# A change to a kernel

A Trainium2 kernel in raw Bass. Each change is traced through the code before it is run; then its result is given, and at the end why.

## The inputs

From the reference program:

~~~python
D_MODEL = 1024
BATCH = 1
SEQ = 256
DEPTH = 2
BRANCH_W = D_MODEL // 2
N_BRANCH = 3
SB_HDIM = 64
SB_HEADS = BRANCH_W // SB_HDIM
SB_QBLOCK = 128
MB_HDIM = 64
MB_HEADS = BRANCH_W // MB_HDIM
MB_BLOCK = 256
MB_TOPK = 3
MB_QCHUNK = 16
ROPE_THETA = 500000.0
ROPE_DIM = MB_HDIM // 4
ML_HEADS = 4
ML_HDIM = BRANCH_W // ML_HEADS
ML_CHUNK = 64
CONV_W = 4
N_GROUPS = 4
EXPERTS_PER_GROUP = 8
N_EXPERTS = N_GROUPS * EXPERTS_PER_GROUP
EXPERT_TOPK = 2
D_EXPERT = D_MODEL // 4
RMS_EPS = 1e-6
P_IN = 10 * BRANCH_W + 2 * ML_HEADS + N_BRANCH * D_MODEL
kernel_name = "hybrid_sb_moba_mlstm_hmoe"
_drawn_inputs = setup_inputs
def setup_inputs(seed: int = 0) -> dict:
    key = jax.random.key(seed)
    ks = jax.random.split(key, 20)
    def nrm(k, shape, scale):
        return jax.random.normal(k, shape, jnp.float32) * scale
    x = nrm(ks[0], (BATCH, SEQ, D_MODEL), 1.0)
    start = jax.random.randint(ks[1], (BATCH,), 0, 4096, dtype=jnp.int32)
    positions = (start[:, None] + jnp.arange(SEQ, dtype=jnp.int32)[None, :]).astype(jnp.int32)
    norm1_g = 1.0 + nrm(ks[2], (DEPTH, D_MODEL), 0.02)
    w_in = nrm(ks[3], (DEPTH, D_MODEL, P_IN), D_MODEL ** -0.5)
    qn_g = 1.0 + nrm(ks[4], (DEPTH, MB_HDIM), 0.02)
    kn_g = 1.0 + nrm(ks[5], (DEPTH, MB_HDIM), 0.02)
    conv_w = nrm(ks[6], (DEPTH, CONV_W, 2 * BRANCH_W), CONV_W ** -0.5)
    i_bias = nrm(ks[7], (DEPTH, ML_HEADS), 0.1)
    f_bias = jnp.linspace(3.0, 6.0, ML_HEADS, dtype=jnp.float32)[None, :] + nrm(ks[8], (DEPTH, ML_HEADS), 0.1)
    ml_gate_b = jnp.concatenate([i_bias, f_bias], axis=-1)
    w_branch = nrm(ks[9], (DEPTH, N_BRANCH, BRANCH_W, D_MODEL), BRANCH_W ** -0.5)
    w_out = nrm(ks[10], (DEPTH, D_MODEL, D_MODEL), D_MODEL ** -0.5)
    norm2_g = 1.0 + nrm(ks[11], (DEPTH, D_MODEL), 0.02)
    w_rg = nrm(ks[12], (DEPTH, D_MODEL, N_GROUPS), D_MODEL ** -0.5)
    b_rg = nrm(ks[13], (DEPTH, N_GROUPS), 0.01)
    w_re = nrm(ks[14], (DEPTH, D_MODEL, N_EXPERTS), D_MODEL ** -0.5)
    b_re = nrm(ks[15], (DEPTH, N_EXPERTS), 0.01)
    w1 = nrm(ks[16], (DEPTH, N_EXPERTS, D_MODEL, D_EXPERT), D_MODEL ** -0.5)
    w3 = nrm(ks[17], (DEPTH, N_EXPERTS, D_MODEL, D_EXPERT), D_MODEL ** -0.5)
    w2 = nrm(ks[18], (DEPTH, N_EXPERTS, D_EXPERT, D_MODEL), D_EXPERT ** -0.5)
    return {"x": x, "positions": positions, "norm1_g": norm1_g, "w_in": w_in,
            "qn_g": qn_g, "kn_g": kn_g, "conv_w": conv_w, "ml_gate_b": ml_gate_b,
            "w_branch": w_branch, "w_out": w_out, "norm2_g": norm2_g,
            "w_rg": w_rg, "b_rg": b_rg, "w_re": w_re, "b_re": b_re,
            "w1": w1, "w3": w3, "w2": w2}
def setup_inputs(seed=0):
    import zlib
    import numpy as np
    out = dict(_drawn_inputs(seed))
    spreads = {}
    factors = {'qn_g': 3.537, 'kn_g': 6.375, 'b_rg': 8.0, 'b_re': 6.714}
    for name, (base, spread) in spreads.items():
        noise = np.random.default_rng([zlib.crc32(name.encode()), seed]).standard_normal(out[name].shape)
        drawn = base * np.exp(spread * noise) if base else spread * noise
        out[name] = jnp.asarray(drawn.astype(out[name].dtype))
    for name, factor in factors.items():
        out[name] = (out[name] * factor).astype(out[name].dtype)
    return out
~~~

## The kernel

This version passes the check below. Parts that the changes do not touch are left out, as marked.

~~~python
from contextlib import ExitStack
import numpy as np
import concourse.bass as bass
from concourse import mybir
ALU = mybir.AluOpType
ACT = mybir.ActivationFunctionType
AX = mybir.AxisListType
F32 = mybir.dt.float32
# ... lines 9 to 14 stand in the diff
NT = SEQ // P
NK = D // P
# ... lines 17 to 20 left out
ML_HEADS = 4
# ... lines 22 to 25 left out
NEG = -1e30
NG, NE, FE = 4, 32, D // 4
NR = NG + NE
EPG = NE // NG
CHUNK = 512
# ... lines 31 to 34 left out
BATCH = 8
HALF = BATCH // 2
BATCHES = NE // BATCH
PAIRS = NE // 2
# ... lines 39 to 45 stand in the diff
EXP_LN, SILU = "natural_log_exp_and_others", "silu_and_others"
# ... lines 47 to 57 left out
def bc(ap, axis, count):
    shape = list(ap.shape)
    shape.insert(axis, count)
    return ap.unsqueeze(axis).broadcast_to(shape)
class Chain:
    def __init__(self, eng, sem):
        self.eng, self.sem, self.n = eng, sem, 0
    def mark(self, ins):
        self.n += 1
        ins.then_inc(self.sem, 1)
        return self.n
    def until(self, n):
        self.eng.wait_ge(self.sem, n)
    def after(self, ins):
        self.until(self.mark(ins))
# ... lines 73 to 87 left out
class Region:
    def __init__(self, nc, at, end):
        self.nc, self.at, self.end = nc, at, end
    def sb(self, name, shape, dt=F32):
        tile = self.nc.alloc_sbuf_tensor_at(name, shape, dt, offset=self.at)
        self.at += -(-int(np.prod(shape[1:])) * (2 if dt == BF16 else 4) // 32) * 32
        assert self.at <= self.end, (name, self.at, self.end)
        return tile
    def part(self, size):
        self.at += size
        assert self.at <= self.end, (self.at, self.end)
        return Region(self.nc, self.at - size, self.at)
    def again(self):
        return Region(self.nc, self.at, self.end)
def tensors(nc, ctx):
# ... lines 103 to 106 left out
    end = nc.sbuf_usable_end // 32 * 32
# ... lines 108 to 113 stand in the diff
    t.eps, t.junk = sb("eps", [P, 1]), sb("junk", [P, 1])
    t.fold, t.index, t.index_i = sb("fold", [P, SLOTS]), sb("index", [P, NE]), sb("index_i", [P, NE], I32)
    t.slot_no = sb("slot_no", [P, SLOTS])
    t.in_group, t.in_group_i = sb("index_in_group", [P, NE]), sb("index_in_group_i", [P, NE], I32)
# ... lines 118 to 121 left out
    t.sq = sb("sum_sq", [P, NT, 3])
    t.msum = sb("sum_sq_both", [P, NT])
    t.wr, t.br = sb("w_router", [P, NK, NR]), sb("b_router", [P, NR])
    t.tri_bf, t.ones_bf = sb("tri_strict_bf", [P, P], BF16), sb("ones_bf", [P, P], BF16)
# ... lines 126 to 128 left out
    t.ring_a = sb("weight_ring", [P, MIX_RING, UNIT])
# ... lines 130 to 132 left out
    sb = one.again().sb
# ... lines 134 to 140 left out
    sb = one_b.sb
    units_one = sb("units_over_attention", [P, 4, UNIT])
    t.act1, t.u = sb("silu_h1", [P, 2, SLOTS]), sb("h3_weighted", [P, 2, SLOTS])
# ... lines 144 to 153 stand in the diff
    r = two.again()
    t.aT = [r.sb(f"xnT_{n}", [P, NK, SEQ], F32R) for n in ("high", "low")]
# ... lines 156 to 161 left out
    once_selT = r.again().sb("unit_over_selectT", [P, UNIT])
# ... lines 163 to 165 left out
    once_XT1 = r.again().sb("unit_over_XT1", [P, UNIT])
    XT1 = r.sb("XT1", [P, NK, BATCH * SLOTS])
    t.wif, t.ifT = r.again().sb("w_if", [P, NK, SLOTS]), Region(nc, r.at + 1024, two.end).sb("if_by_feature", [P, SEQ])
    units_gate = r.sb("unit_over_gates", [P, UNIT])
# ... lines 170 to 182 stand in the diff
    t.ring_a_at, t.split_at = [10, 11, 6, 8], 12
    three = whole.again()
    t.slot_i = three.again().sb("slot_no_i", [P, SLOTS], I32)
    sb = three.again().sb
    t.ta, t.tb, t.tw = sb("attn_a", [P, 4, 384]), sb("attn_b", [P, 4, 384]), sb("attn_w", [P, 4, 384])
    t.convw, t.convr = sb("conv_w", [P, 4 * 2 * NC]), sb("conv_rows", [4 * 2 * NC, P])
    sb = spare.sb
# ... lines 190 to 198 left out
    sb = r.sb
    t.xT = three.again().sb("xT_router", [P, NK, SEQ])
    t.XT = [sb("XT0", [P, NK, BATCH * SLOTS]), XT1]
    sel_at = r.at
    t.sel, t.selw = sb("select", [P, NT, BATCH, 2, SLOTS], F32R), sb("select_weighted", [P, NT, BATCH, SLOTS])
# ... lines 204 to 207 left out
    t.ps_a = ctx.enter_context(nc.psum_tensor("ps_a", [P, 4, 512], F32))
# ... lines 209 to 214 stand in the diff
    return t
def mixer_unit(sp, t, d, l, u, sem):
    kind, c = STREAM[u // 2]
    h = u % 2
    if kind == "in":
        src = d.w_in[l].rearrange("(k p) n -> p k n", p=P)[:, 4 * h:4 * h + 4, c:c + CHUNK]
    elif kind == "branch":
# ... lines 222 to 228 stand in the diff
def setup(nc, t, d):
    E = t.expert_sems
    squared, rs_ready, ach = E("next_sum_sq"), E("next_rstd"), E("next_act_chain")
    xs_ready = E("next_x_scaled")
    constants, pos_in, x_in = t.constants, t.pos_in, t.x_in
    FILLED, NUMBERED, MASKED = 8, 11, 16
# ... lines 235 to 244 stand in the diff
        for buf, v in fills:
            nc.gpsimd.memset(buf[:, :], v).then_inc(constants, 1)
        nc.gpsimd.iota(t.index_i[:, :], pattern=[[1, NE]], base=0, channel_multiplier=0).then_inc(constants, 1)
        nc.gpsimd.iota(t.slot_i[:, :], pattern=[[1, SLOTS]], base=1, channel_multiplier=0).then_inc(constants, 1)
        nc.gpsimd.iota(t.in_group_i[:, :], pattern=[[0, NG], [1, EPG]], base=0, channel_multiplier=0).then_inc(constants, 1)
        pool.wait_ge(constants, FILLED)
        for buf, cmp, row, part, fill in [
# ... lines 252 to 255 left out
                (t.neg_mask, ALU.is_ge, -1, 1, NEG)]:
            nc.gpsimd.affine_select(out=buf[:, :], in_=buf[:, :], compare_op=cmp, fill=fill, base=0,
# ... lines 258 to 264 stand in the diff
        ch = Chain(act, ach)
        nc.scalar.preload_act_table_set(EXP_LN)
        for tt in range(NT):
            act.wait_ge(x_in[tt], 16)
            nc.scalar.activation(t.xs[:, tt, :], t.x[:, tt, :], ACT.Square,
                                 accum_out=t.msum[:, tt:tt + 1]).then_inc(squared, 1)
# ... lines 271 to 275 left out
        for tt in range(NT):
            nc.scalar.activation(t.xs[:, tt, CHUNK:], t.x[:, tt, CHUNK:], ACT.Copy,
                                 scale=t.rs[:, tt:tt + 1]).then_inc(ach, 1)
    def run_vector(dve):
# ... lines 280 to 284 left out
        for to, ints in ((t.in_group, t.in_group_i), (t.index, t.index_i), (t.slot_no, t.slot_i)):
            v.tensor_copy(to[:, :], ints[:, :])
        dve.wait_ge(rs_ready, 1)
        for tt in range(NT):
            v.tensor_scalar(t.xs[:, tt, 0:CHUNK], t.x[:, tt, 0:CHUNK], t.rs[:, tt:tt + 1], None,
                            ALU.mult).then_inc(xs_ready, 1)
        dve.wait_ge(constants, MASKED)
# ... lines 292 to 298 stand in the diff
    ch.after(v.tensor_copy(t.pos[:, :], t.pos_i[:, :]))
    ch.after(v.tensor_tensor(t.ang[:, :, :], bc(t.pos[:, :], 2, ROT), bc(t.freq[:, :], 1, NT), ALU.mult))
# ... lines 301 to 308 left out
        ch.after(v.scalar_tensor_tensor(out=t.ang[:, :, :], in0=t.turn[:, :, :], scalar=-c,
                                        in1=t.ang[:, :, :], op0=ALU.mult, op1=ALU.add))
    ch.after(v.tensor_scalar(t.turn[:, :, :], t.ang[:, :, :], np.pi / 2, -two_pi, ALU.is_gt, ALU.mult))
    ch.after(v.scalar_tensor_tensor(out=t.turn[:, :, :], in0=t.ang[:, :, :], scalar=np.pi / 2,
                                    in1=t.turn[:, :, :], op0=ALU.add, op1=ALU.add))
# ... lines 314 to 316 left out
def layer(nc, t, d, l):
    S = t.mixer_sems
    last_layer = l == DEPTH - 1
# ... lines 320 to 350 left out
    ang_ready, trig_ready = S("angles_ready"), S("trig_ready")
    dch, ach = S("dve_chain"), S("act_chain")
# ... lines 353 to 363 stand in the diff
    unit_used, y_first = S("unit_used"), S("y_first_half")
    sel_ready, selw_ready = S("select_ready"), S("weighted_ready")
# ... lines 366 to 385 stand in the diff
    banks, gathers = 0, 0
# ... lines 387 to 414 left out
    for p in range(PAIRS):
        last = p == PAIRS - 1
# ... lines 417 to 428 left out
        if last:
# ... lines 430 to 442 stand in the diff
    outputs(PAIRS - 1)
# ... lines 444 to 454 left out
    def place_of(n):
        return ONCE_UNITS.index(n) if n in ONCE_UNITS else ONCE + turn[n] % RING
    def unit_buf(n):
        return t.once[ONCE_UNITS.index(n)] if n in ONCE_UNITS else t.ring[turn[n] % RING]
    def load_unit(sp, n):
        kind, e = order[n]
        src = {"w1": d.w1, "w3": d.w3, "w2": d.w2}[kind][l, e].rearrange("(p k) n -> p (k n)", p=P)
        sp.dma_start(unit_buf(n), src).then_inc(unit_in[place_of(n)], 16)
    def arrived(eng, n):
        eng.wait_ge(unit_in[place_of(n)], 16 * (1 if n in ONCE_UNITS else turn[n] // RING + 1))
    def mixer_begins(eng, of):
        eng.wait_ge(t.mixer_cleared, of * len(t.mixer_sems.runs()))
# ... lines 467 to 475 stand in the diff
        def split_last(u):
            sp.wait_ge(lo_ready, 2 * (u + 1))
        def units_ahead(u):
# ... lines 479 to 494 left out
            elif u == MIX_UNITS - 1:
# ... lines 496 to 513 left out
                for i in range(12, RING):
                    sp.wait_ge(part_used, MIX_PARTS - SPLITS + 2 * ((i - 12) // 2 + 1))
# ... lines 516 to 521 stand in the diff
                for src, dst in [
# ... lines 523 to 560 left out
        if not last_layer:
            mixer_begins(sp, l + 1)
            load_gain1(sp, t, d, l + 1)
            for u in range(MIX_RING):
                for at in (t.ring_a_at[u], t.split_at)[:1 if u else 2]:
                    sp.wait_ge(unit_used, max(c for n, c in enumerate(used) if place_of(n) == ONCE + at))
                mixer_unit(sp, t, d, l + 1, u, t.ahead[u])
        else:
# ... lines 569 to 579 stand in the diff
# ... lines 580 to 582 left out
        pool.wait_ge(xhi, NK)
        pool.wait_ge(xn_split, NK)
# ... lines 585 to 595 left out
        if not last_layer:
            pool.wait_ge(rows_given, 4)
# ... lines 598 to 603 stand in the diff
        mm, tr = nc.tensor.matmul, nc.tensor.transpose
# ... lines 605 to 775 left out
        def branch(b, halves=(0, 1)):
# ... lines 777 to 818 left out
        def idle_work(count):
            for _ in range(count):
                mm(ps_y[:, 0, 0:P], t.ident[:, :], t.ones[:, :], start=True, stop=True)
# ... lines 822 to 824 left out
        for b in range(2):
# ... lines 826 to 829 left out
            last.then_inc(x_tr, 1)
        for q in range(2, PARTS):
            last = out_tile(q)
# ... lines 833 to 839 stand in the diff
# ... lines 840 to 843 left out
# ... lines 844 to 850 stand in the diff
# ... lines 851 to 853 left out
# ... lines 854 to 877 stand in the diff
# ... lines 878 to 895 left out
        def first_rows():
            for tt in range(NT):
# ... lines 898 to 903 stand in the diff
# ... lines 904 to 909 left out
        def hidden(e, n):
# ... lines 911 to 917 left out
            for w in range(2):
# ... lines 919 to 922 left out
                for i in range(2):
                    for c in range(TILES):
                        ins = mm(ps_h[c * SLOTS:(c + 1) * SLOTS, w * FE:(w + 1) * FE], xT[:, 2 * c + i, slots],
                                 unit[:, 2 * c + i, :], start=w == 0 and i == 0, stop=i == 1,
                                 skip_group_check=True)
                        if i == 1:
                            ins.then_inc(unit_used, 1)
        def outputs(p, n):
# ... lines 931 to 934 left out
# ... lines 935 to 940 stand in the diff
                        c = 2 * e + j
                        w2 = unit_buf(n + e)[:, j * D + n2 * 512:j * D + (n2 + 1) * 512]
                        mm(ps_y[c * SLOTS:(c + 1) * SLOTS, n2, :], t.hid[p % 2][:, e, j, :], w2, start=True,
                           stop=True, skip_group_check=True).then_inc(done, 1)
# ... lines 945 to 947 left out
        with pe.Fori(0, rounds) as r:
            for what, arg in steps:
# ... lines 950 to 953 left out
                elif what == "first":
                    bank = first_step_bank(arg)
                    if arg == 0:
# ... lines 957 to 962 stand in the diff
                    kind, k = STEPS[i]
                    if uses:
                        pe.wait_ge(taken, uses)
# ... lines 966 to 974 left out
                    last.then_inc(given, 1)
# ... lines 976 to 991 stand in the diff
                            last.then_inc(s_done, 1)
                elif what == "hT":
                    e, uses = arg
                    pe.wait_ge(h_copied, e + 1)
                    if uses:
                        pe.wait_ge(taken, uses)
# ... lines 998 to 1011 left out
    def run_scalar(act):
        ch = Chain(act, ach)
        A = nc.scalar.activation
# ... lines 1015 to 1145 left out
        for half in range(2):
            split(2)
            act.wait_ge(merged, 5 + half)
            A(aT[0][:, 4 * half:4 * half + 4, :], gates[:, NC + 4 * half:NC + 4 * half + 4, :],
              ACT.Copy).then_inc(merged_hi, 1)
        split(8)
        def rstd(tt, summed, done):
            act.wait_ge(summed, tt + 1)
# ... lines 1154 to 1163 stand in the diff
            return b.rearrange("p (k q) -> p k q", k=NK)
# ... lines 1165 to 1175 stand in the diff
            act.wait_ge(rs_ready, tt + 1)
            act.wait_ge(xg_ready[tt], parts)
# ... lines 1178 to 1198 stand in the diff
            for k in range(6):
# ... lines 1200 to 1206 left out
        with act.Fori(0, rounds) as r:
            for what, arg in steps:
# ... lines 1209 to 1238 left out
                elif what == "hT":
# ... lines 1240 to 1243 left out
                    A(t.act1[:, :, :], ps_x[:, 0:2 * SLOTS].rearrange("p (j s) -> p j s", j=2),
                      ACT.Silu).then_inc(silu_h, 1)
                elif what == "y":
                    p, n = arg
                    for n2 in range(2):
                        act.wait_ge(*((y_first, TILES * (p + 1)), (unit_used, used[n]))[n2])
                        if p:
# ... lines 1251 to 1273 stand in the diff
        ch = Chain(dve, dch)
# ... lines 1275 to 1379 left out
        split(12)
# ... lines 1381 to 1386 stand in the diff
        for q in range(2):
            dve.wait_ge(mb_sq, q + 1)
            v.tensor_reduce(hss[:, q, :], xs[:, q, :].rearrange("p (h n) -> p h n", n=HD), AX.X,
                            ALU.add).then_inc(mb_ss, 1)
# ... lines 1391 to 1414 left out
        def merge(b, half):
# ... lines 1416 to 1422 left out
            ins = v.tensor_tensor(gb, ps, gb, ALU.mult)
            if b:
                ch.after(ins)
                ins = v.tensor_tensor(g0, g0, gb, ALU.add)
# ... lines 1427 to 1431 left out
        ch.after(v.scalar_tensor_tensor(out=ta[:, :, :], in0=psA[:, :, 0:384], scalar=float(ML_HD) ** -0.5,
                                        in1=ta[:, :, :], op0=ALU.mult, op1=ALU.mult))
# ... lines 1434 to 1464 left out
        def sum_squares(tt, squared, count, done):
            dve.wait_ge(squared, count)
            v.tensor_tensor(t.msum[:, tt:tt + 1], t.sq[:, tt, 0:1], t.sq[:, tt, 1:2], ALU.add).then_inc(done, 1)
        def low(tt):
            dve.wait_ge(xn_hi_done, tt + 1)
            v.scalar_tensor_tensor(out=t.xn_lo[tt][:, :], in0=t.xg[tt][:, :], scalar=t.rs[:, tt:tt + 1],
                                   in1=t.xn_hi[tt][:, :].bitcast(F32), op0=ALU.mult,
                                   op1=ALU.subtract).then_inc(xn_lo_done, 1)
        def logits_out(tt):
            dve.wait_ge(logits_done, tt + 1)
# ... lines 1475 to 1480 stand in the diff
        dve.wait_ge(out_parts, 1)
        add_out(0, out[1][:, 0, :], slice(CHUNK, D))
        group_x(0, slice(CHUNK, D), 2)
# ... lines 1484 to 1542 stand in the diff
            "p (t e) -> p t e", t=NT), scalar=1.0, in1=t.A[:, :, :], op0=ALU.add, op1=ALU.mult))
# ... lines 1544 to 1555 left out
        def first_rows():
            for k in (6, 7):
                dve.wait_ge(rows_given, k // 2 + 1)
                ins = v.tensor_scalar(t.XT[0][:, k, :], first_bank(k), t.g2K[:, k:k + 1], None, ALU.mult)
# ... lines 1560 to 1575 stand in the diff
        ch.after(v.tensor_tensor(t.w1[:, :, :], t.w1[:, :, :], t.ohg[:, :, :], ALU.mult))
# ... lines 1577 to 1585 left out
        with dve.Fori(0, rounds) as r:
            for what, arg in steps:
# ... lines 1588 to 1595 left out
                elif what == "hT":
# ... lines 1597 to 1610 left out
                    dve.wait_ge(hid_ready, e + 1)
                elif what == "y":
                    p, _ = arg
                    for n2 in range(2):
                        dve.wait_ge(yhi_done, 2 * p + n2 + 1)
# ... lines 1616 to 1628 stand in the diff
                dve.wait_ge(go_dve, 1)
                dve.sem_clear(go_dve)
                select(0, 0)
# ... lines 1632 to 1646 stand in the diff
                                ALU.mult).then_inc(xs_ready, 1)
    return run_sync, run_gpsimd, run_tensor, run_scalar, run_vector
def build_program(nc, d):
    with ExitStack() as ctx:
        t = tensors(nc, ctx)
        stages = [setup(nc, t, d)] + [layer(nc, t, d, l) for l in range(DEPTH)]
        with nc.Block(no_gpsimd_drain=True) as block:
            @block.sync
            def _(sp):
# ... lines 1656 to 1698 left out
~~~

## The check

Each version is built for the chip and then run in the instruction-level simulator with its race detector on. The run must end, and the outputs must be finite and agree with the reference within bounds. A version can fail by a data race, a semaphore race, a deadlock, NaN or inf, wrong values, a read of memory that it has not written, or a refusal by the build. The simulator fills memory that was never written with NaN and refuses most reads of bytes that still belong to an earlier tile.

## Change 1, to the kernel above

~~~diff
--- before.py
+++ after.py
@@ -9,6 +9,7 @@
 F32R = mybir.dt.float32r
 BF16 = mybir.dt.bfloat16
 I32 = mybir.dt.int32
+U32 = mybir.dt.uint32
 P = 128
 SEQ, D = 256, 1024
 DEPTH = 2
@@ -39,7 +40,7 @@
 UNIT = 2048
 PART = UNIT // 2
 SPLITS = 6
-ONCE_UNITS = (4, 5, 9)
+ONCE_UNITS = (4, 5, 3, 21)
 MIX_RING = 4
 PARTS = 4
 TILES = P // SLOTS
@@ -108,6 +109,7 @@
     ctx.enter_context(nc.sbuf_tensor("arena", [P, (end - base) // 4], F32))
     whole = Region(nc, base, end)
     sb = whole.sb
+    once_x = whole.again().sb("unit_over_x", [P, UNIT])
     t.x = sb("x_res", [P, NT, D])
     t.ident, t.trineg, t.tri = (sb(n, [P, P]) for n in ("ident", "trineg", "tri"))
     t.neg_mask, t.ones, t.negones = (sb(n, [P, P]) for n in ("neg_mask", "ones", "negones"))
@@ -144,10 +146,9 @@
     t.lg = sb("logits", [P, NT, NR])
     t.gmax, t.gsum, t.gkmin = (sb(n, [P, NT]) for n in ("group_max", "group_sum", "group_key_min"))
     t.gexp, t.ohg, t.keyg = (sb(n, [P, NT, NG]) for n in ("group_exp", "group_pick", "group_key"))
-    t.m1, t.m2, t.kmin, t.er, t.w1, t.w2 = (sb(n, [P, NT, NG]) for n in (
-        "first_max", "second_max", "key_min", "max_ratio", "first_w", "second_w"))
-    t.em, t.key, t.oh1, t.oh2 = (sb(n, [P, NT, NE]) for n in (
-        "expert_rest", "expert_key", "first_pick", "second_pick"))
+    t.er, t.w1, t.w2 = (sb(n, [P, NT, NG]) for n in ("max_ratio", "first_w", "second_w"))
+    t.oh1, t.oh2 = (sb(n, [P, NT, NE]) for n in ("first_pick", "second_pick"))
+    t.tops, t.top_at = sb("top_logits", [P, NT, NG, EPG]), sb("top_places", [P, NT, NG, EPG], U32)
     t.A = sb("assigned", [P, NT, NE], BF16)
     t.most = sb("most_tokens", [P, 2])
     two = whole.part(73728)
@@ -170,13 +171,12 @@
     t.xs = r.again().sb("scaled_x", [P, NT, D])
     once_y = r.again().sb("unit_over_y", [P, UNIT])
     t.yhi, t.ylo = r.sb("y_hi", [P, D], F32R), r.sb("y_lo", [P, D], F32R)
-    t.ylo_sink = Region(nc, r.at - 4 * D, two.end).sb("squares_of_last_quarter", [P, CHUNK])
     spare = r.again()
     xn_first.append(r.sb("xn_first_lo", [P, D], F32R))
     t.xn_hi, t.xn_lo = ([first, second] for first, second in zip(xn_first, xn_second))
     units_split = split_buffers.sb("units_over_splits", [P, 6, UNIT])
     one_, split_ = ([b[:, i, :] for i in range(n)] for b, n in ((units_one, 4), (units_split, 6)))
-    t.once = [once_y[:, :], once_XT1[:, :], once_selT[:, :]]
+    t.once = [once_y[:, :], once_XT1[:, :], once_selT[:, :], once_x[:, :]]
     t.ring = [one_[0], one_[2], one_[1], one_[3], units_branch[:, 0, :], units_branch[:, 1, :], t.ring_a[:, 2, :],
               units_gate[:, :], t.ring_a[:, 3, :], units_branch[:, 2, :], t.ring_a[:, 0, :], t.ring_a[:, 1, :]]
     t.ring += [split_[i] for i in (0, 3, 1, 4, 2, 5)]
@@ -209,6 +209,7 @@
     t.ps_b = ctx.enter_context(nc.psum_tensor("ps_b", [P, 4, 512], F32))
     t.mixer_sems, t.expert_sems, t.lasting_sems = (Sems(nc, ctx) for _ in range(3))
     L = t.lasting_sems
+    t.first_part = L("first_part_in")
     t.ahead, t.gain_in = [L(f"mixer_units_ahead{i}") for i in range(MIX_RING)], L("gain1_in")
     t.constants, t.pos_in, t.x_in = L("constants"), L("positions_loaded"), [L(f"x_tile{i}") for i in range(NT)]
     t.mixer_cleared, t.experts_cleared = L("mixer_sems_cleared"), L("expert_sems_cleared")
@@ -222,7 +223,12 @@
         src = d.w_branch[l, c].rearrange("(c p) n -> p c n", p=P)[:, :, h * CHUNK:(h + 1) * CHUNK]
     else:
         src = d.w_out[l].rearrange("(j p) n -> p j n", p=P)[:, 4 * h:4 * h + 4, c * CHUNK:(c + 1) * CHUNK]
-    sp.dma_start(t.ring_a[:, u % MIX_RING, :].rearrange("p (k n) -> p k n", k=4), src).then_inc(sem, 16)
+    to = t.ring_a[:, u % MIX_RING, :].rearrange("p (k n) -> p k n", k=4)
+    if u == 0:
+        sp.dma_start(to[:, 0:2, :], src[:, 0:2, :]).then_inc(t.first_part, 16)
+        sp.dma_start(to[:, 2:4, :], src[:, 2:4, :]).then_inc(sem, 16)
+    else:
+        sp.dma_start(to, src).then_inc(sem, 16)
 def load_gain1(sp, t, d, l):
     sp.dma_start(t.gain1[:, :], d.norm1_g[l].rearrange("(k p) -> p k", p=P),
                  allow_slow_non_contiguous=True).then_inc(t.gain_in, 16)
@@ -235,10 +241,11 @@
     def run_sync(sp):
         for tt in range(NT):
             sp.dma_start(t.x[:, tt, :], d.x[0, tt * P:(tt + 1) * P, :]).then_inc(x_in[tt], 16)
+        mixer_unit(sp, t, d, 0, 0, t.ahead[0])
+        load_gain1(sp, t, d, 0)
+        for u in range(1, MIX_RING):
+            mixer_unit(sp, t, d, 0, u, t.ahead[u])
         sp.dma_start(t.pos_i[:, :], d.positions[0].rearrange("(t p) -> p t", p=P), allow_slow_non_contiguous=True).then_inc(pos_in, 16)
-        load_gain1(sp, t, d, 0)
-        for u in range(MIX_RING):
-            mixer_unit(sp, t, d, 0, u, t.ahead[u])
     def run_gpsimd(pool):
         fills = [(t.ones, 1.0), (t.eps, EPS), (t.ident, 0.0), (t.trineg, -1.0), (t.tri, 1.0), (t.tri_strict, 1.0),
                  (t.neg_mask, 0.0), (t.negones, -1.0)]
@@ -258,7 +265,7 @@
                                     pattern=[[row, P]], channel_multiplier=part).then_inc(constants, 1)
     def run_tensor(pe):
         pe.wait_ge(constants, 1)
-        for _ in range(10):
+        for _ in range(16):
             nc.tensor.matmul(t.ps_a[:, 0, 0:P], t.ones[:, :], t.ones[:, :], start=True, stop=True)
         pe.wait_ge(constants, MASKED)
     def run_scalar(act):
@@ -292,7 +299,6 @@
         v.tensor_copy(t.tri_bf[:, :], t.tri_strict[:, :])
         v.tensor_copy(t.ones_bf[:, :], t.ones[:, :])
         v.tensor_reduce(t.fold[:, :], t.ident[:, :].rearrange("p (c s) -> p s c", c=TILES), AX.X, ALU.add)
-        dve.wait_ge(pos_in, 16)
     return run_sync, run_gpsimd, run_tensor, run_scalar, run_vector
 def angles(nc, dve, t, chain):
     ch, v = chain, nc.vector
@@ -353,11 +359,10 @@
     router_in, wr_ready = S("router_loads"), S("router_scaled")
     out_parts, if_T = S("out_parts"), S("if_T_copied")
     xg_ready = [S("x_grouped_first"), S("x_grouped_second")]
-    x_tr, xT_first, xT_second = S("x_transposed"), S("xT_first_half"), S("xT_second_half")
+    x_tr, xT_act, xT_dve = S("x_transposed"), S("xT_by_scalar"), S("xT_by_vector")
     sq_done, msum_ready, rs_ready = S("sum_sq_done"), S("sum_sq_both"), S("rstd_ready")
-    xT_third, xT_last = S("xT_third_quarter"), S("xT_last_quarter")
-    logits_done, gexp_in, gexp_done, er_in, er_done, picked, counted = (S(n) for n in (
-        "logits_done", "group_exp_in", "group_exp_done", "ratio_in", "ratio_done", "picked", "counted"))
+    logits_done, exps_in, exps_done, picked, counted = (S(n) for n in (
+        "logits_done", "exps_in", "exps_done", "picked", "counted"))
     S = t.expert_sems
     xn_hi_done, xn_lo_done, rounds_ready = S("xn_high_done"), S("xn_low_done"), S("rounds_ready")
     unit_in = [S(f"unit_in{i}") for i in range(len(t.once) + len(t.ring))]
@@ -366,20 +371,21 @@
     rows_given, rows_act, rows_dve = S("first_rows_given"), S("first_rows_act"), S("first_rows_dve")
     first_given, first_taken, given, taken = S("first_given"), S("first_taken"), S("bank_given"), S("bank_taken")
     h_copied, silu_h, hid_ready = S("h_copied"), S("silu_h_done"), S("hid_ready")
-    yhi_done, ylo_done, s_done, s_last, x_added = (S(n) for n in (
-        "y_high_done", "y_low_done", "scattered", "last_scattered", "x_added"))
+    yhi_done, ylo_done, s_done, s_last, x_out = (S(n) for n in (
+        "y_high_done", "y_low_done", "scattered", "last_scattered", "x_out"))
+    x_in_sums, counts_read = S("x_in_sums"), S("counts_read")
     esq_done, esum_ready, next_rs = S("next_sum_sq"), S("next_sum_sq_both"), S("next_rstd")
     xs_ready, next_chain = S("next_x_scaled"), S("next_act_chain")
     round_over, stored = S("round_over"), S("stored")
     round_chain, again_chain = S("round_dve_chain"), S("again_dve_chain")
     go_pe, go_act, go_dve = S("go_on_pe"), S("go_on_act"), S("go_on_dve")
     of_a_round = [unit_used, y_first, sel_ready, selw_ready, rows_given, rows_act, rows_dve, first_given, first_taken,
-                  given, taken, h_copied, silu_h, hid_ready, yhi_done, ylo_done, s_done, s_last, x_added, round_over,
+                  given, taken, h_copied, silu_h, hid_ready, yhi_done, ylo_done, s_done, s_last, round_over,
                   round_chain, again_chain, *unit_in]
     psP, psA = t.ps_a, t.ps_b
     ps_h, ps_x, ps_y = t.ps_b[:, 0, :], t.ps_b[:, 1, :], t.ps_b[:, 2:4, :]
     logits = [psA[:, tt, 0:NR] for tt in range(NT)]
-    counts = psP[:, 3, :]
+    counts = psA[:, 3, :]
     SMALLS = 8
     ROUTER = 6
     order, used, steps = [], [], []
@@ -430,13 +436,13 @@
             outputs(p - 1)
         if p == 0:
             steps.extend((("first", 1), ("first", 2)))
-        elif p == 1:
-            steps.append(("first_selT", 0))
         if p:
             gather()
             if not last:
                 steps.append(("scatter", p - 1))
         hidden_T(2 * p + 1)
+        if p == 0:
+            steps.append(("first_selT", 0))
         if last:
             steps.append(("scatter", p - 1))
         select_next()
@@ -467,9 +473,9 @@
     def experts_begin(eng):
         eng.wait_ge(t.experts_cleared, (l + 1) * len(t.expert_sems.runs()))
     def first_step_bank(i):
-        return psP[:, (0, 1, 3)[i], :]
+        return psA[:, (2, 3, 2)[i], :]
     def first_bank(k):
-        return psP[:, k // 2, k % 2 * 256:(k % 2 + 1) * 256]
+        return psA[:, k // 2, k % 2 * 256:(k % 2 + 1) * 256]
     def run_sync(sp):
         def after_branch(b):
             sp.wait_ge(part_used, PARTS * (FIRST_BRANCH + b + 1))
@@ -516,6 +522,11 @@
                     if i == RING - 2:
                         load_unit(sp, ONCE_UNITS[2])
                     load_unit(sp, ring_units[i])
+                sp.wait_ge(x_in_sums, 1)
+                sp.wait_ge(xg_ready[0], 2)
+                sp.wait_ge(xg_ready[1], 3)
+                sp.wait_ge(sq_done, 5)
+                load_unit(sp, ONCE_UNITS[3])
         for u in range(MIX_RING, MIX_UNITS):
             if u == MIX_RING + 2:
                 sp.wait_ge(begun, 2)
@@ -569,11 +580,11 @@
             for n in range(2):
                 for tt in range(NT):
                     c = slice(n * CHUNK, (n + 1) * CHUNK)
-                    sp.wait_ge(x_added, 2 * n + tt + 1)
+                    sp.wait_ge(x_out, 2 * n + tt + 1)
                     sp.dma_start(d.out[0, tt * P:(tt + 1) * P, c], t.x[:, tt, c]).then_inc(stored, 16)
             sp.wait_ge(stored, 64)
     def run_gpsimd(pool):
-        pool.wait_ge(t.ahead[0], 16 * (l + 1))
+        pool.wait_ge(t.first_part, 16 * (l + 1))
         nc.gpsimd.tensor_copy(mix_buf(whi, 0), mix_raw(0)).then_inc(begun, 1)
         if l:
             pool.wait_ge(xs_ready, NT)
@@ -598,6 +609,7 @@
             pool.wait_ge(rows_act, 3)
             pool.wait_ge(selw_ready, NT)
             pool.wait_ge(unit_in[PLACES - 1], 16)
+            pool.wait_ge(unit_in[place_of(ONCE_UNITS[3])], 16)
             for run in t.mixer_sems.runs():
                 nc.gpsimd.sem_clear(run).then_inc(t.mixer_cleared, 1)
     def run_tensor(pe):
@@ -833,7 +845,7 @@
         last.then_inc(out_parts, 1)
         third_quarter(0)
         last_quarter(0).then_inc(part_used, 1)
-        pe.wait_ge(xT_first, 2)
+        pe.wait_ge(xT_act, 2)
         pe.wait_ge(wr_ready, 1)
         for tt in range(NT):
             for k in range(4):
@@ -844,7 +856,7 @@
         transposed(psA[:, 2, :], 0, 4, 4)
         third_quarter(2)
         last_quarter(2).then_inc(part_used, 1)
-        pe.wait_ge(xT_second, 1)
+        pe.wait_ge(xT_dve, 1)
         for k in range(4, NK):
             last = router(k, 0)
         last.then_inc(logits_done, 1)
@@ -854,24 +866,27 @@
         transposed(psA[:, 3, :], 1, 4, 2)
         pe.wait_ge(xm_added, 4)
         transposed(psA[:, 2, :], 1, 6, 2)
-        pe.wait_ge(xT_third, 1)
+        pe.wait_ge(xT_act, 3)
         for k in (4, 5):
             router(k, 1)
-        pe.wait_ge(xT_last, 1)
+        pe.wait_ge(xT_dve, 2)
         for k in (6, 7):
             last = router(k, 1)
         last.then_inc(logits_done, 1)
-        idle_work(12)
+        def x_to_sums(tt, n2):
+            return mm(psP[:, 2 * tt + n2, :], t.ident[:, :], t.x[:, tt, n2 * CHUNK:(n2 + 1) * CHUNK], start=True,
+                      stop=False, skip_group_check=True)
         experts_begin(pe)
+        x_to_sums(0, 0); x_to_sums(0, 1); x_to_sums(1, 0)
         pe.wait_ge(picked, 1)
         mm(counts[:, 0:2 * NE], t.tri_bf[:, :], t.A[:, :, :].rearrange("p t e -> p (t e)"), start=True, stop=True,
            skip_group_check=True)
         mm(counts[:, NE:2 * NE], t.ones_bf[:, :], t.A[:, 0, :], start=False, stop=True,
            skip_group_check=True).then_inc(counted, 1)
         for tt in range(NT):
-            last = mm(ps_x[:, 0:NE], t.ones_bf[:, :], t.A[:, tt, :], start=tt == 0, stop=tt == NT - 1)
+            last = mm(counts[:, 2 * NE:3 * NE], t.ones_bf[:, :], t.A[:, tt, :], start=tt == 0, stop=tt == NT - 1)
         last.then_inc(counted, 1)
-        idle_work(2)
+        x_to_sums(1, 1).then_inc(x_in_sums, 1)
         def rows(bank, q):
             for i in range(2):
                 k = 2 * q + i
@@ -898,6 +913,8 @@
                 pe.wait_ge(sel_ready, tt + 1)
                 pe.wait_ge(xn_hi_done, tt + 1)
                 for k in range(NK):
+                    if tt == 0 and k == NK - 2:
+                        pe.wait_ge(counts_read, 1)
                     features = slice(k * P, (k + 1) * P)
                     mm(first_bank(k), t.xn_hi[tt][:, features], t.sel[:, tt, :, 0, :], start=tt == 0 and k % 2 == 0,
                        stop=False, skip_group_check=True)
@@ -935,6 +952,8 @@
             pe.wait_ge(hid_ready, 2 * p + 2)
             if p:
                 pe.wait_ge(ylo_done, 2 * p)
+            else:
+                pe.wait_ge(first_taken, 3)
             for n2, done in enumerate((y_first, unit_used)):
                 for e in range(2):
                     for j in range(2):
@@ -957,6 +976,7 @@
                         pe.wait_ge(selw_ready, NT)
                     else:
                         pe.wait_ge(sel_ready, 2 * NT)
+                        pe.wait_ge(first_taken, 1)
                     (select_T(bank, arg - 1) if arg else slot_weights(bank)).then_inc(first_given, 1)
                 elif what == "gather":
                     n, i, uses = arg
@@ -976,16 +996,14 @@
                 elif what == "scatter":
                     p = arg
                     for n2 in range(2):
-                        if p == 0:
-                            pe.wait_ge(first_taken, 2 + n2)
                         pe.wait_ge(yhi_done, 2 * p + n2 + 1)
                         pe.wait_ge(ylo_done, 2 * p + n2 + 1)
                         for tt in range(NT):
                             for y in (t.yhi, t.ylo):
                                 last = mm(psP[:, 2 * tt + n2, :],
                                           t.selT[p // HALF % 2][:, p % HALF, tt * P:(tt + 1) * P],
-                                          y[:, n2 * 512:(n2 + 1) * 512], start=p == 0 and y is t.yhi,
-                                          stop=p == PAIRS - 1 and y is t.ylo)
+                                          y[:, n2 * 512:(n2 + 1) * 512], start=False,
+                                          stop=p == PAIRS - 1 and y is t.ylo, skip_group_check=True)
                             if p == PAIRS - 1:
                                 last.then_inc(s_last, 1)
                         if p < PAIRS - 1:
@@ -1154,10 +1172,10 @@
             r = t.rs[:, tt:tt + 1]
             ch.after(A(r, t.msum[:, tt:tt + 1], ACT.Ln, bias=t.eps[:, :], scale=1.0 / D))
             A(r, r, ACT.Exp, scale=-0.5).then_inc(done, 1)
-        def square(tt, cols, i, done, before):
+        def square(tt, of, count, i, done, before):
             if before:
                 act.wait_ge(done, before)
-            A(t.selw[:, :, :, :].rearrange("p t e s -> p (t e s)")[:, 0:cols.stop - cols.start], t.x[:, tt, cols],
+            A(t.selw[:, :, :, :].rearrange("p t e s -> p (t e s)")[:, 0:count], of,
               ACT.Square, accum_out=t.sq[:, tt, i:i + 1]).then_inc(done, 1)
         halves = [slice(n * CHUNK, (n + 1) * CHUNK) for n in range(2)]
         def grouped(b):
@@ -1165,11 +1183,11 @@
         act.wait_ge(merged_lo, 2)
         act.wait_ge(xm_added, 1)
         for tt in range(NT):
-            square(tt, halves[0], 0, sq_done, tt)
+            square(tt, t.x[:, tt, halves[0]], CHUNK, 0, sq_done, tt)
         for b in range(2):
             act.wait_ge(x_tr, b + 1)
             A(t.xT[:, 2 * b:2 * b + 2, :], psA[:, b, :].rearrange("p (k n) -> p k n", k=2),
-              ACT.Copy).then_inc(xT_first, 1)
+              ACT.Copy).then_inc(xT_act, 1)
         A(grouped(t.xg[1][:, :])[:, :, 0:P // 2], t.x[:, 1, 0:CHUNK].rearrange("p (q k) -> p k q", k=NK),
           ACT.Copy).then_inc(xg_ready[1], 1)
         def x_normalised(tt, parts):
@@ -1178,21 +1196,21 @@
             A(t.xn_hi[tt][:, :], t.xg[tt][:, :], ACT.Copy, scale=t.rs[:, tt:tt + 1]).then_inc(xn_hi_done, 1)
         experts_begin(act)
         act.wait_ge(xm_added, 2)
-        square(0, halves[1], 1, sq_done, 2)
+        square(0, t.x[:, 0, halves[1]], CHUNK, 1, sq_done, 2)
         rstd(0, msum_ready, rs_ready)
         x_normalised(0, 2)
         act.wait_ge(xm_added, 3)
-        square(1, slice(CHUNK, CHUNK + 256), 1, sq_done, 3)
+        square(1, t.x[:, 1, CHUNK:CHUNK + 256], 256, 1, sq_done, 3)
         act.wait_ge(x_tr, 4)
-        A(t.xT[:, 4:6, P:], psA[:, 3, 0:256].rearrange("p (k n) -> p k n", k=2), ACT.Copy).then_inc(xT_third, 1)
+        A(t.xT[:, 4:6, P:], psA[:, 3, 0:256].rearrange("p (k n) -> p k n", k=2), ACT.Copy).then_inc(xT_act, 1)
         act.wait_ge(xm_added, 4)
-        square(1, slice(CHUNK + 256, D), 2, sq_done, 4)
+        square(1, t.x[:, 1, CHUNK + 256:], 256, 2, sq_done, 4)
         rstd(1, msum_ready, rs_ready)
         x_normalised(1, 3)
-        act.wait_ge(gexp_in, 1)
-        A(t.gexp[:, :, :], t.gexp[:, :, :], ACT.Exp).then_inc(gexp_done, 1)
-        act.wait_ge(er_in, 1)
-        A(t.er[:, :, :], t.er[:, :, :], ACT.Exp).then_inc(er_done, 1)
+        act.wait_ge(exps_in, 1)
+        A(t.gexp[:, :, :], t.gexp[:, :, :], ACT.Exp).then_inc(exps_done, 1)
+        act.wait_ge(exps_in, 2)
+        A(t.er[:, :, :], t.er[:, :, :], ACT.Exp).then_inc(exps_done, 1)
         nc.scalar.preload_act_table_set(SILU)
         act.wait_ge(router_in, 16 * ROUTER)
         def first_rows():
@@ -1251,23 +1269,22 @@
                             act.wait_ge(s_done, 2 * (p - 1) + n2 + 1)
                         A(t.yhi[:, n2 * 512:(n2 + 1) * 512], ps_y[:, n2, :], ACT.Copy).then_inc(yhi_done, 1)
             with act.If(r + 1 < rounds):
-                act.wait_ge(x_added, 4)
+                act.wait_ge(s_last, 4)
                 act.sem_inc(round_over, 1)
                 act.wait_ge(go_act, 1)
                 act.sem_clear(go_act)
                 first_rows()
         if not last_layer:
             nc.scalar.preload_act_table_set(EXP_LN)
-            for n in range(2):
-                for tt in range(NT):
-                    act.wait_ge(x_added, 2 * n + tt + 1)
-                    if n + tt < 2:
-                        square(tt, halves[n], n, esq_done, 2 * n + tt)
+            for i, (n, tt) in enumerate(((0, 0), (0, 1), (1, 1))):
+                act.wait_ge(s_last, 2 * n + tt + 1)
+                square(tt, psP[:, 2 * tt + n, :], CHUNK, n, esq_done, i)
             act.wait_ge(esum_ready, NT)
             Chain(act, next_chain).after(A(t.rs[:, :], t.msum[:, :], ACT.Ln, bias=t.eps[:, :], scale=1.0 / D))
             A(t.rs[:, :], t.rs[:, :], ACT.Exp, scale=-0.5).then_inc(next_rs, 1)
             act.wait_ge(next_rs, 1)
             mixer_begins(act, l + 1)
+            act.wait_ge(x_out, 4)
             for tt in range(NT):
                 A(xs[:, tt, CHUNK:], t.x[:, tt, CHUNK:], ACT.Copy, scale=t.rs[:, tt:tt + 1]).then_inc(next_chain, 1)
     def run_vector(dve):
@@ -1381,6 +1398,7 @@
         sb_softplus(0); if_bias(); split(4)
         split(1); conv(0); log_f(); split(3)
         if l == 0:
+            dve.wait_ge(t.pos_in, 16)
             angles(nc, dve, t, ch).then_inc(ang_ready, 1)
         out_low(0, 0, sb_e); split(4)
         sb_softplus(1); split(1); conv(1); split(3)
@@ -1475,6 +1493,16 @@
             dve.wait_ge(rs_ready, tt + 1)
             return ch.mark(v.scalar_tensor_tensor(out=t.lg[:, tt, :], in0=logits[tt], scalar=t.rs[:, tt:tt + 1],
                                                   in1=t.br[:, :], op0=ALU.mult, op1=ALU.add))
+        four = "p t (g e) -> p t g e"
+        groups, rest = t.lg[:, :, 0:NG], t.lg[:, :, NG:].rearrange(four, g=NG)
+        def tops(tt):
+            for g in range(NG):
+                last = v.max(t.tops[:, tt, g, :], rest[:, tt, g, :])
+            return ch.mark(last)
+        def top_places(tt):
+            for g in range(NG):
+                last = v.max_index(t.top_at[:, tt, g, :], t.tops[:, tt, g, :], rest[:, tt, g, :])
+            return ch.mark(last)
         third, last = slice(CHUNK, CHUNK + 256), slice(CHUNK + 256, D)
         group_x(0, slice(0, CHUNK), 1)
         experts_begin(dve)
@@ -1484,59 +1512,46 @@
         sum_squares(0, sq_done, 3, msum_ready)
         low(0)
         dve.wait_ge(x_tr, 3)
-        v.tensor_copy(t.xT[:, 4:, 0:P], psA[:, 2, :].rearrange("p (k n) -> p k n", k=4)).then_inc(xT_second, 1)
+        v.tensor_copy(t.xT[:, 4:, 0:P], psA[:, 2, :].rearrange("p (k n) -> p k n", k=4)).then_inc(xT_dve, 1)
+        ch.until(logits_out(0))
+        first_tops = tops(0)
         dve.wait_ge(out_parts, 2)
         add_out(1, out[1][:, 1, 0:256], third)
         group_x(1, third, 3)
         dve.wait_ge(part_used, MIX_PARTS)
         add_out(1, psP[:, 3, 0:256], last)
         group_x(1, last, 4)
-        logits_out(0)
         dve.wait_ge(x_tr, 5)
-        v.tensor_copy(t.xT[:, 6:, P:], psA[:, 2, 0:256].rearrange("p (k n) -> p k n", k=2)).then_inc(xT_last, 1)
+        v.tensor_copy(t.xT[:, 6:, P:], psA[:, 2, 0:256].rearrange("p (k n) -> p k n", k=2)).then_inc(xT_dve, 1)
         dve.wait_ge(sq_done, 5)
         v.scalar_tensor_tensor(out=t.msum[:, 1:2], in0=t.sq[:, 1, 0:1], scalar=t.sq[:, 1, 1:2], in1=t.sq[:, 1, 2:3],
                                op0=ALU.add, op1=ALU.add).then_inc(msum_ready, 1)
+        ch.until(first_tops)
+        top_places(0)
         ch.until(logits_out(1))
-        four = "p t (g e) -> p t g e"
-        groups, rest = t.lg[:, :, 0:NG], t.lg[:, :, NG:].rearrange(four, g=NG)
-        em, key, oh1, oh2, A = (b[:, :, :].rearrange(four, g=NG) for b in (t.em, t.key, t.oh1, t.oh2, t.A))
-        place_in_group = bc(t.in_group[:, :], 1, NT)
-        n = ch.mark(v.tensor_reduce(t.m1[:, :, :], rest, AX.X, ALU.max))
+        oh1, oh2, A = (b[:, :, :].rearrange(four, g=NG) for b in (t.oh1, t.oh2, t.A))
         g = ch.mark(v.tensor_reduce(t.gmax[:, :], groups, AX.X, ALU.max))
-        ch.until(n)
-        n = ch.mark(v.tensor_tensor(key, rest, bc(t.m1[:, :, :], 3, EPG), ALU.is_equal))
+        ch.until(tops(1))
+        n = top_places(1)
         ch.until(g)
         g = ch.mark(v.tensor_tensor(t.keyg[:, :, :], groups, bc(t.gmax[:, :], 2, NG), ALU.is_equal))
         ch.until(n)
-        n = ch.mark(v.scalar_tensor_tensor(out=t.key[:, :, :], in0=t.key[:, :, :], scalar=-64.0,
-                                           in1=place_in_group, op0=ALU.mult, op1=ALU.add))
+        in_group = t.in_group[:, :].rearrange("p (g e) -> p g e", g=NG)
+        for i, oh in enumerate((oh1, oh2)):
+            for tt in range(NT):
+                n = ch.mark(v.tensor_tensor(oh[:, tt], in_group, bc(t.top_at[:, tt, :, i], 2, EPG), ALU.is_equal))
         ch.until(g)
         g = ch.mark(v.scalar_tensor_tensor(out=t.keyg[:, :, :], in0=t.keyg[:, :, :], scalar=-64.0,
                                            in1=bc(t.index[:, 0:NG], 1, NT), op0=ALU.mult, op1=ALU.add))
         ch.until(n)
-        n = ch.mark(v.tensor_reduce(t.kmin[:, :, :], key, AX.X, ALU.min))
+        n = ch.mark(v.tensor_tensor(A, oh1, oh2, ALU.add))
         ch.until(g)
-        g = ch.mark(v.tensor_reduce(t.gkmin[:, :], t.keyg[:, :, :], AX.X, ALU.min))
+        ch.after(v.tensor_reduce(t.gkmin[:, :], t.keyg[:, :, :], AX.X, ALU.min))
+        ch.after(v.tensor_tensor(t.ohg[:, :, :], t.keyg[:, :, :], bc(t.gkmin[:, :], 2, NG), ALU.is_equal))
         ch.until(n)
-        n = ch.mark(v.tensor_tensor(oh1, key, bc(t.kmin[:, :, :], 3, EPG), ALU.is_equal))
-        ch.until(g)
-        g = ch.mark(v.tensor_tensor(t.ohg[:, :, :], t.keyg[:, :, :], bc(t.gkmin[:, :], 2, NG), ALU.is_equal))
-        ch.until(n)
-        n = ch.mark(v.scalar_tensor_tensor(out=t.em[:, :, :], in0=t.oh1[:, :, :], scalar=NEG,
-                                           in1=t.lg[:, :, NG:], op0=ALU.mult, op1=ALU.add))
-        v.tensor_tensor(t.gexp[:, :, :], groups, bc(t.gmax[:, :], 2, NG), ALU.subtract).then_inc(gexp_in, 1)
-        ch.until(n)
-        ch.after(v.tensor_reduce(t.m2[:, :, :], em, AX.X, ALU.max))
-        n = ch.mark(v.tensor_tensor(key, em, bc(t.m2[:, :, :], 3, EPG), ALU.is_equal))
-        v.tensor_tensor(t.er[:, :, :], t.m2[:, :, :], t.m1[:, :, :], ALU.subtract).then_inc(er_in, 1)
-        ch.until(n)
-        ch.after(v.scalar_tensor_tensor(out=t.key[:, :, :], in0=t.key[:, :, :], scalar=-64.0,
-                                           in1=place_in_group, op0=ALU.mult, op1=ALU.add))
-        ch.after(v.tensor_reduce(t.kmin[:, :, :], key, AX.X, ALU.min))
-        ch.after(v.tensor_tensor(oh2, key, bc(t.kmin[:, :, :], 3, EPG), ALU.is_equal))
-        ch.after(v.tensor_tensor(A, oh1, oh2, ALU.add))
         v.tensor_tensor(A, A, bc(t.ohg[:, :, :], 3, EPG), ALU.mult).then_inc(picked, 1)
+        v.tensor_tensor(t.gexp[:, :, :], groups, bc(t.gmax[:, :], 2, NG), ALU.subtract).then_inc(exps_in, 1)
+        v.tensor_tensor(t.er[:, :, :], t.tops[:, :, :, 1], t.tops[:, :, :, 0], ALU.subtract).then_inc(exps_in, 1)
         dve.wait_ge(picked, 1)
         dve.wait_ge(counted, 1)
         ch.after(v.scalar_tensor_tensor(out=t.place[:, :, :], in0=counts[:, 0:2 * NE].rearrange(
@@ -1560,16 +1575,17 @@
                 if k % 2:
                     ins.then_inc(rows_dve, 1)
         select(0, 0)
+        dve.wait_ge(counted, 2)
+        v.tensor_reduce(t.most[:, 0:1], counts[:, 2 * NE:3 * NE], AX.X, ALU.max).then_inc(counts_read, 1)
         low(1)
         big = float(1.5 * 2 ** 23)
-        dve.wait_ge(counted, 2)
-        ch.after(v.tensor_reduce(t.most[:, 0:1], ps_x[:, 0:NE], AX.X, ALU.max))
+        dve.wait_ge(counts_read, 1)
         ch.after(v.tensor_scalar(t.most[:, 1:2], t.most[:, 0:1], SLOTS / 2 - 0.5, 1.0 / SLOTS, ALU.add, ALU.mult))
         ch.after(v.tensor_scalar(t.most[:, 1:2], t.most[:, 1:2], big, -big, ALU.add, ALU.add))
         v.tensor_copy(t.rounds[:, :], t.most[0:1, 1:2]).then_inc(rounds_ready, 1)
-        dve.wait_ge(gexp_done, 1)
+        dve.wait_ge(exps_done, 1)
         ch.after(v.tensor_reduce(t.gsum[:, :], t.gexp[:, :, :], AX.X, ALU.add))
-        dve.wait_ge(er_done, 1)
+        dve.wait_ge(exps_done, 2)
         ch.after(v.tensor_scalar(t.w1[:, :, :], t.er[:, :, :], 1.0, None, ALU.add))
         ch.after(v.tensor_tensor(t.w1[:, :, :], t.w1[:, :, :], bc(t.gsum[:, :], 2, NG), ALU.mult))
         ch.after(v.reciprocal(t.w1[:, :, :], t.w1[:, :, :]))
@@ -1616,13 +1632,6 @@
                         c = slice(n2 * 512, (n2 + 1) * 512)
                         v.tensor_tensor(t.ylo[:, c], ps_y[:, n2, :], t.yhi[:, c].bitcast(F32),
                                         ALU.subtract).then_inc(ylo_done, 1)
-            for n in range(2):
-                for tt in range(NT):
-                    dve.wait_ge(s_last, 2 * n + tt + 1)
-                    c = slice(n * CHUNK, (n + 1) * CHUNK)
-                    v.tensor_tensor(t.x[:, tt, c], psP[:, 2 * tt + n, :], t.x[:, tt, c],
-                                    ALU.add).then_inc(x_added, 1)
-            dve.wait_ge(x_added, 4)
             rch.until(rch.n)
             with dve.If(r + 1 < rounds):
                 dve.sem_inc(round_over, 1)
@@ -1632,15 +1641,26 @@
                 select(0, 1)
                 first_rows()
                 weigh(0, Chain(dve, again_chain))
+        def sums_to_x(n, tt):
+            dve.wait_ge(s_last, 2 * n + tt + 1)
+            v.tensor_copy(t.x[:, tt, n * CHUNK:(n + 1) * CHUNK], psP[:, 2 * tt + n, :]).then_inc(x_out, 1)
+        sums_to_x(0, 0)
+        sums_to_x(0, 1)
+        sums_to_x(1, 0)
         if not last_layer:
             last = Chain(dve, again_chain)
             last.n = 1
-            last.after(v.scalar_tensor_tensor(
-                out=t.ylo_sink[:, :], in0=t.x[:, 1, CHUNK:], scalar=1.0, in1=t.x[:, 1, CHUNK:], op0=ALU.mult,
-                op1=ALU.mult, accum_out=t.sq[:, 1, 1:2]))
-            sum_squares(0, esq_done, 3, esum_ready)
+            dve.wait_ge(x_out, 3)
+            squared = last.mark(v.scalar_tensor_tensor(
+                out=t.h[:, :], in0=t.x[:, 0, CHUNK:], scalar=1.0, in1=t.x[:, 0, CHUNK:], op0=ALU.mult,
+                op1=ALU.mult, accum_out=t.sq[:, 0, 1:2]))
+        sums_to_x(1, 1)
+        if not last_layer:
+            last.until(squared)
+            sum_squares(0, esq_done, 1, esum_ready)
             sum_squares(1, esq_done, 3, esum_ready)
             mixer_begins(dve, l + 1)
+            dve.wait_ge(x_out, 4)
             dve.wait_ge(next_rs, 1)
             for tt in range(NT):
                 v.tensor_scalar(xs[:, tt, 0:CHUNK], t.x[:, tt, 0:CHUNK], t.rs[:, tt:tt + 1], None,
~~~

### Trace

1. Hunks in order.
- `U32` is added. `ONCE_UNITS` becomes (4, 5, 3, 21), and `once_x` [P, 2048] lies over `t.x` as the fourth once-buffer.
- The router buffers become `tops` and `top_at` (U32). `ylo_sink` goes.
- New semaphores: `first_part`, `x_in_sums`, `counts_read`, `x_out`. The xT and exp semaphores are merged. Unit 0 loads in two DMAs.
- The `pos_i` load moves last and its wait moves to `angles`. Warm-up is 16 matmuls.
- `counts` moves from psP bank 3 to psA bank 3. `first_step_bank` becomes psA (2, 3, 2) and `first_bank` becomes psA bank k//2. `first_selT` moves to p == 0.
- Sync loads unit 21 over x and stores behind `x_out`. Pool gets two waits.
- PE: `x_to_sums` seeds psP banks 0 to 3. The totals matmul goes to `counts[:, 64:96]`. New waits on `counts_read` and `first_taken`. Scatter uses `start=False`.
- ACT: `square` takes an operand and reads psP at the layer's end.
- DVE: `max` and `max_index` routing, `sums_to_x`, squares into `t.h`.

2. The counts bank on PE. With NE = 32, three groups write psA bank 3.
- M1: `mm(counts[:, 0:2 * NE], t.tri_bf, ..., start=True ...)`, columns 0:64.
- M2: columns 32:64, `start=False`, `.then_inc(counted, 1)`, so `counted` = 1.
- M3 (tt = 0, `start=True`) and M4 (tt = 1, `start=False`): `mm(counts[:, 2 * NE:3 * NE], ...)`, columns 64:96, then `counted` = 2.
Does M3's start spoil M1 and M2? The Trainium skill, "PSUM — Partial Sum Buffer", says a first matmul clears the written bits of its bank and not the data. M2 precedes M3, and nothing accumulates on columns 0:64 afterwards. M4 adds onto columns that M3 set, so the values stay right.

3. The counts bank on DVE. The reader is `dve.wait_ge(picked, 1)`, `dve.wait_ge(counted, 1)`, then `scalar_tensor_tensor(out=t.place, in0=counts[:, 0:2 * NE]...)`. That wait is met when M2 completes. PE has no wait between M2 and M3, so M3 and M4 write bank 3 on all 128 partitions while DVE may be reading bank 3. In the passing version M3 and M4 went to `ps_x[:, 0:NE]`, which is ps_b bank 1, while `counts` was ps_a bank 3, so `counted` ≥ 1 was enough. Now both are one bank. Is there a line that orders the `place` read after M4? `dve.wait_ge(counted, 2)` stands only after `select(0, 0)`, later than the read. Is there one that holds M3 until the read ends? `pe.wait_ge(counts_read, 1)` stands only in `first_rows` at k = 6. The lines of both sequences are printed without a gap. The same page states that a TensorE write and a VectorE read in one bank and quadrant collide even on disjoint columns. Columns 0:64 against 64:96 therefore do not help: this pair is unordered in both layers.

4. Skip flags. M3 and M4 carry no `skip_group_check`, while M1 and M2 in that bank do. M2 ended with `stop=True` and M3 opens with `start=True`, so no group is open in the bank by the printed flags. What the builder checks here, the Trainium skill does not say.

5. `first_rows` against `counts`. k = 6, 7 map to psA bank 3, and k = 6 at tt = 0 has `start=True`. `pe.wait_ge(counts_read, 1)` precedes it. `counts_read` is raised by the `t.most` reduce, which DVE issues after the `place` step finished through `ch.after`. Can it deadlock? The reduce needs `counted` = 2, and `select(0, 0)` precedes it. PE raises `counted` before `first_rows`, so there is no cycle. Banks 0 and 1 hold `logits`, read by `logits_out` before `picked`, which PE awaited. In later rounds `counts_read` stays 1, as it is outside `of_a_round`, and the wait passes.

6. `x_to_sums`. It writes psP bank 2·tt + n2: banks 0, 1, 2 first, bank 3 last. Bank 3 was read by `add_out(1, psP[:, 3, 0:256], last)`, which raises `xm_added` to 4, and PE passed `pe.wait_ge(xm_added, 4)` earlier. That wait also covers the writes of `t.x` that the identity matmuls read. Where `out[...]` lies is left out. Scatter p = 0 adds onto set bits, later rounds keep adding, and `sums_to_x` copies x plus all rounds once. The arithmetic matches the old per-round add.

7. Unit 21 over x. 2048 floats equal NT·D = 2·1024. The DMA follows `x_in_sums` ≥ 1, `xg_ready` 2 and 3, and `sq_done` ≥ 5. `x_in_sums` sits on the last matmul, and the Trainium skill, "TensorE: Matmul & The Clock Gate", says matmuls end in program order, which covers the earlier PE reads. The five squares give `sq_done` 1 to 5. `xg_ready[1]` counts ACT's copy plus two `group_x(1, ...)` calls, 3. `sums_to_x` overwrites x after `s_last`, behind all expert matmuls. The reload in a second round is among the lines left out.

8. Layer end. ACT squares bank 0 at `s_last` ≥ 1, bank 2 at ≥ 2, bank 3 at ≥ 4. DVE's `sums_to_x(0, 0)` reads bank 0 at `s_last` ≥ 1, `(0, 1)` bank 2 at ≥ 2, `(1, 1)` bank 3 at ≥ 4. Both engines are released by the same increment onto the same bank, with nothing between them. The PSUM page counts a ScalarE read against a VectorE read as a collision too. This is a second unordered pair, met at the end of layer 0, after step 3. The sums are consistent: tile 0 needs `sq[0, 0]` (`esq_done` 1) and DVE's `sq[0, 1]`; tile 1 needs `esq_done` 3.

9. Merged semaphores. `xT_act` reaches 1, 2, 3 from ACT alone, with waits at 2 and 3. `xT_dve` reaches 1, 2. `exps_in` and `exps_done` reach 1 then 2 from one engine each. `first_part` and `t.ahead[0]` each gain 16 per layer. Pool's `mix_raw(0)` waits on `first_part`; the reader of the second half is left out.

10. Router. `tops(0)` follows `ch.until(logits_out(0))`, `top_places(0)` follows `ch.until(first_tops)`, and tile 1 is chained likewise. `top_at` is fully written before the `is_equal` through `ch.until(n)`. EPG = 8 values per group feed `max`; indices 0 to 7 convert exactly. `er` is `tops[1] − tops[0]`, as before. `A` is chained before its product with `ohg`.

11. First-step banks. psA banks 2 and 3 are also `ps_y`. Step 2 reuses bank 2 behind `first_taken` ≥ 1, and `outputs(0)` waits `first_taken` ≥ 3. The waits on `rows_act` and `rows_dve` before step 0 are not printed.

12. Weighing. The build has no printed violation of an operand rule, though U32 input and the unflagged M3 leave some risk. The first printed fault is step 3: PE's M3 and M4 in psA bank 3 against DVE's `place` read, released at `counted` = 1. It stands on every schedule as an unordered pair. Step 8 follows as a read-against-read conflict. The forecast is a data race, a PSUM bank conflict on the counts bank in layer 0.

Verdict before the run: it fails with a data race (chance of passing: 17 in 100).

### Result

The version failed with a data race.

~~~text
PsumBankConflict: PSUM bank conflict (core 0): DVE READ(ps_b) and the earlier PE WRITE(ps_b) both use PSUM bank 7, partitions 0-31, and nothing orders them: the earlier instruction is PE instruction #1955 and engine DVE is only synchronized with PE instructions through #1953.
Prior Instruction I-3262 :  PE Matmult out=[dt.float32@ps_b_set+1600:[[2048, 128], [1, 32]]] in=[dt.bfloat16@assigned_112_set+32:[[64, 128], [1, 32]], dt.bfloat16@ones_bf_81_set:[[128, 128], [1, 128]]] start_tensor_calc=False stop_tensor_calc=True tile_size=(128, 128) tile_position=(0, 0)  update:S[counted]++1
Current Instruction I-10679 : DVE TensorScalarPtr wait:S[counted]>=1 out=[dt.float32@place_83_set:[[64, 128], [1, 64]]] in=[dt.float32@ps_b_set+1536:[[2048, 128], [1, 64]], 1, dt.bfloat16@assigned_112_set:[[64, 128], [1, 64]]] op0=AluOpType.add reverse0=False op1=AluOpType.mult reverse1=False apply_transpose=False is_tensor_scalar_addr=False is_scalar_tensor_tensor=True is_tensor_tensor_scan=False negate_second_output=False  update:S[dve_chain]++1
~~~

## Trying a fix

Step 3 found it: the PE write `I-3262`, #1955, is M4 into `counts[:, 64:96]`, and the DVE `place` read `I-10679` has PE only through #1953, M2. The read must await `counted` = 2. Step 8 names the same slip: ACT and DVE both read psP banks after one `s_last`.

~~~diff
--- before.py
+++ after.py
@@ -1278,5 +1278,5 @@
             nc.scalar.preload_act_table_set(EXP_LN)
             for i, (n, tt) in enumerate(((0, 0), (0, 1), (1, 1))):
-                act.wait_ge(s_last, 2 * n + tt + 1)
+                act.wait_ge(x_out, 2 * n + tt + 1)
                 square(tt, psP[:, 2 * tt + n, :], CHUNK, n, esq_done, i)
             act.wait_ge(esum_ready, NT)
@@ -1554,5 +1554,5 @@
         v.tensor_tensor(t.er[:, :, :], t.tops[:, :, :, 1], t.tops[:, :, :, 0], ALU.subtract).then_inc(exps_in, 1)
         dve.wait_ge(picked, 1)
-        dve.wait_ge(counted, 1)
+        dve.wait_ge(counted, 2)
         ch.after(v.scalar_tensor_tensor(out=t.place[:, :, :], in0=counts[:, 0:2 * NE].rearrange(
             "p (t e) -> p t e", t=NT), scalar=1.0, in1=t.A[:, :, :], op0=ALU.add, op1=ALU.mult))
~~~

M3 and M4 need nothing from the `place` read, so the wait for 2 ends, and `counts_read` holds the next write to that bank. ACT's squares wait for `x_out` 1, 2 and 4, raised by the copies out of the same banks; those copies need no square, so no cycle forms. The left-out waits before first step 0, whose bank moved, and the handling of unit 21 in later rounds may hide another fault. Chance of passing: 69 in 100.

The patched version passed the check.

The patched version passed, in the simulator and not on a chip. Both hunks ran together, so the ACT one is not proven alone. The patch cures the fault and keeps the change. It gives up the overlap of the `place` read with M3 and M4, and of each square with its bank's copy, and the later `dve.wait_ge(counted, 2)` now adds nothing. Totals in another bank would separate this pair too, provided that the other accesses to that bank were ordered against them. The forecast's two closing doubts guess at left-out lines.

## Why change 1 failed

The rule comes from the Trainium skill, "PSUM — Partial Sum Buffer": two engines on one bank and quadrant collide even on disjoint columns. On a chip an overlap raises `PSUM_COLLISION` and the reader mostly gets wrong data (not run). In the kernel before the change the totals went to `ps_x[:, 0:NE]` in `ps_b` and `counts` lay in `ps_a`, so separate banks protected the read.

The trace in hindsight. Step 3 decided it and holds. The result settles step 4 and the build doubt of step 12: the build accepted the unflagged M3 and the U32 operand, and the simulator ran M3 and M4 before it reported the race. The conflict of step 8, ACT and DVE reading psP, was never reached in the failing run, and no run shows it alone. The patched version does not have it, since its squares wait for `x_out`. Steps 6, 7, 9 and 11 rested partly on left-out lines: `out[...]`, the second-round reload, the reader of the second half, and the waits before the first step.

To carry over. When a change moves a matmul output into a PSUM bank that another engine reads, check that every matmul into that bank is ordered against the read: either the reader's wait covers it, or it waits until the read has ended. Disjoint columns of one bank and quadrant give no protection.
